# A change to a kernel

A Trainium2 kernel in Tile. Each change is traced through the code before it is run; then its result is given, and at the end why.

## The inputs

From the reference program:

~~~python
D_MODEL = 1024
BATCH = 1
SEQ = 512
DEPTH = 2
CHUNK = 64
N_META = 16
N_A_LAYERS = DEPTH // 2
N_B_LAYERS = DEPTH - N_A_LAYERS
D_RNN = 3 * D_MODEL // 2
N_LRU_BLOCKS = 16
LRU_BLOCK = D_RNN // N_LRU_BLOCKS
LRU_C = 8.0
CONV_A_WIDTH = 4
N_FOX_HEADS = 16
FOX_HEAD_DIM = D_MODEL // N_FOX_HEADS
Q_BLOCK = 128
D_FF = ((8 * D_MODEL // 3 + 255) // 256) * 256
CONV_F_WIDTH = 3
DN_ALPHA = (2 * DEPTH) ** 0.25
DN_BETA = (8 * DEPTH) ** -0.25
LN_EPS = 1e-5
kernel_name = "yoco_rglru_fox_convffn_deepnorm"
_drawn_inputs = setup_inputs
def setup_inputs(seed: int = 0) -> dict:
    key = jax.random.key(seed)
    ks = jax.random.split(key, 24)
    f32 = jnp.float32
    d = D_MODEL
    def nrm(k, shape, scale):
        return jax.random.normal(k, shape, f32) * scale
    u = jax.random.uniform(ks[9], (N_A_LAYERS, D_RNN), f32, 0.9, 0.999)
    a0 = u ** (1.0 / LRU_C)
    lam = jnp.log(a0) - jnp.log1p(-a0)
    kv_w = jnp.concatenate([
        nrm(ks[11], (d, d), d ** -0.5),
        nrm(ks[12], (d, d), d ** -0.5 * DN_BETA),
        nrm(ks[13], (d, N_FOX_HEADS), d ** -0.5),
    ], axis=1)
    return {
        "x": nrm(ks[0], (BATCH, SEQ, d), 1.0),
        "meta": nrm(ks[1], (N_META, d), 1.0),
        "a_w_in": nrm(ks[2], (N_A_LAYERS, d, 2 * D_RNN), d ** -0.5),
        "a_conv_w": nrm(ks[3], (N_A_LAYERS, CONV_A_WIDTH, D_RNN), CONV_A_WIDTH ** -0.5),
        "a_conv_b": nrm(ks[4], (N_A_LAYERS, D_RNN), 0.02),
        "a_w_r": nrm(ks[5], (N_A_LAYERS, N_LRU_BLOCKS, LRU_BLOCK, LRU_BLOCK), LRU_BLOCK ** -0.5),
        "a_b_r": nrm(ks[6], (N_A_LAYERS, D_RNN), 0.02),
        "a_w_i": nrm(ks[7], (N_A_LAYERS, N_LRU_BLOCKS, LRU_BLOCK, LRU_BLOCK), LRU_BLOCK ** -0.5),
        "a_b_i": nrm(ks[8], (N_A_LAYERS, D_RNN), 0.02),
        "a_lambda": lam,
        "a_w_out": nrm(ks[10], (N_A_LAYERS, D_RNN, d), D_RNN ** -0.5 * DN_BETA),
        "kv_w": kv_w,
        "kv_f_b": jax.random.uniform(ks[14], (N_FOX_HEADS,), f32, 1.0, 4.0),
        "b_w_in": nrm(ks[15], (N_B_LAYERS, d, 2 * d), d ** -0.5),
        "b_w_out": nrm(ks[16], (N_B_LAYERS, d, d), d ** -0.5 * DN_BETA),
        "f_w_in": nrm(ks[17], (DEPTH, d, 2 * D_FF), d ** -0.5),
        "f_conv_w": nrm(ks[18], (DEPTH, CONV_F_WIDTH, 2 * D_FF), CONV_F_WIDTH ** -0.5),
        "f_conv_b": nrm(ks[19], (DEPTH, 2 * D_FF), 0.02),
        "f_w_out": nrm(ks[20], (DEPTH, D_FF, d), D_FF ** -0.5 * DN_BETA),
        "ln1_g": 1.0 + nrm(ks[21], (DEPTH, d), 0.02),
        "ln1_b": nrm(ks[22], (DEPTH, d), 0.02),
        "ln2_g": 1.0 + nrm(ks[23], (DEPTH, d), 0.02),
        "ln2_b": nrm(jax.random.fold_in(key, 99), (DEPTH, d), 0.02),
    }
def setup_inputs(seed=0):
    import zlib
    import numpy as np
    out = dict(_drawn_inputs(seed))
    spreads = {}
    factors = {'a_b_r': 64.0,
     'a_b_i': 58.895,
     'kv_f_b': 166.704,
     'f_conv_b': 6.282,
     'kv_w': 3.006,
     'b_w_in': 4.486,
     'b_w_out': 3.584}
    for name, (base, spread) in spreads.items():
        noise = np.random.default_rng([zlib.crc32(name.encode()), seed]).standard_normal(out[name].shape)
        drawn = base * np.exp(spread * noise) if base else spread * noise
        out[name] = __import__('jax').numpy.asarray(drawn.astype(out[name].dtype))
    for name, factor in factors.items():
        out[name] = (out[name] * factor).astype(out[name].dtype)
    return out
~~~

## The kernel

This version passes the check below. Parts that the changes do not touch are left out, as marked.

~~~python
import math
from contextlib import ExitStack
import concourse.bass as bass
import concourse.tile as tile
from concourse import mybir
from concourse._compat import with_exitstack
F32 = mybir.dt.float32
F32R = mybir.dt.float32r
AF = mybir.ActivationFunctionType
ALU = mybir.AluOpType
AX = mybir.AxisListType
D, SEQ, META = 1024, 512, 16
T = SEQ + META
RNN, FF, HEADS, HD = 1536, 2816, 16, 64
KD, KR, KF = D // 128, RNN // 128, FF // 128
ALPHA = 4.0 ** 0.25
EPS = 1e-5
PAD = 4
SLOT = PAD + T
NG, NL = 45, 3
AHEAD, EARLY, URGENT = 50, 200, 200
BEFORE = "g0 g0 g1 g1"
SUMMED = "p1 p1"
STARTED = "v1 p1 p1"
PLAN = [
    "- v1 v1 v1", "v1 p2 p2 p2", "g2 p2 g2 -", "p3 p3 p3 p3", "- g3 g3 p4", "p4 g4 p4 p4", "v2 v2 v2 v2", "v2 g4 p5 p5",
    "p5 p5 g5 g5", "p6 p6 p6 p6", "v3 v3 v3 v3+p7", "v3 g6 p7 p7", "p7 - g6 g7", "g7 e e e", "e e e e", "- e e e"]
LRU_W = 960
LRU_AT = {"00": 0, "11": 128, "22": 256, "2": 384, "1": 416, "mid": 544, "12": 672, "10": 704, "mid lo": 832}
ORDER = "R3 R4 R5 S0 L0 R6 S1 R7 R8 L1 R9 S2 R10 R11 L2 G0 S3 G1 L3 G2 F0 F1 F2 G3 F3 " \
    "G4 F4 G5 F5 G6 F6 G7 G8 G9 F7 F8 F9 G10 F10 G11 F11"
P_ACW, P_ACB, P_BR, P_BI, P_LAM = 0, 48, 60, 72, 84
P_FC = 96
P_LN = P_FC + 2 * 4 * 44
NPRM = P_LN + 2 * 4 * 8
class Slot:
    def __init__(self, ap):
        self.f, self.r = ap.bitcast(F32), ap.bitcast(F32R)
class Memory:
    def __init__(self, pool, n, name):
        self.pool, self.idle, self.count, self.name = pool, list(range(n)), 0, name
    def take(self, dtype):
        p = Place()
        p.owner, p.i = self, self.idle.pop(0)
        self.count += 1
        p.ap = self.pool.tile([128, 2 * SLOT], dtype, tag=f"{self.name}{p.i}", bufs=1, name=f"{self.name}_{self.count}")
        p.slots = [Slot(p.ap[:, :SLOT]), Slot(p.ap[:, SLOT:])]
        return p
class Place:
    def __getitem__(self, j):
        return self.slots[j]
    def free(self):
        self.owner.idle.append(self.i)
@with_exitstack
def trunk(ctx: ExitStack, tc: tile.TileContext, d, out):
    nc = tc.nc
    const = ctx.enter_context(tc.tile_pool(name="const", bufs=1))
    psum = ctx.enter_context(tc.tile_pool(name="psum", bufs=1, space=bass.MemoryType.PSUM))
    mem, loads = Memory(const, NG, "g"), Memory(const, NL, "l")
    turn, reserved = [0], set()
    def fresh_bank(i):
        return psum.tile([128, 512], F32, tag=f"b{i}", bufs=1, name="bank")
    def bank():
        while turn[0] % 8 in reserved:
            turn[0] += 1
        turn[0] += 1
        return fresh_bank((turn[0] - 1) % 8)
    prm = const.tile([128, NPRM], F32, name="prm")
    cst = const.tile([128, 272], F32, name="cst")
    small = const.tile([128, 176], F32, name="small")
    shifts = const.tile([128, 2 * KD], F32, name="shifts")
    ones = const.tile([128, 128], F32, name="ones")
    fb = const.tile([128, HEADS], F32, name="fb")
    ident, tri = cst[:, 0:128], cst[:, 128:256]
    eps = small[:, 36:37]
    def col(i):
        return prm[:, i:i + 1]
    line, late = [None], [None]
    def kept(x, engine):
        if line[0]:
            tc.stamp_issue_order_token(x.ins, line[0] + engine)
        return x
    def tt(eng, o, a, b, op):
        return kept(eng.tensor_tensor(o, a, b, op=op), "v" if eng is nc.vector else "p")
    def stt(o, a, s, b, op0, op1):
        return kept(nc.vector.scalar_tensor_tensor(o, in0=a, scalar=s, in1=b, op0=op0, op1=op1), "v")
    def act(o, i, f, order=None, **k):
        x = nc.scalar.activation(o, i, f, **k)
        if order:
            tc.stamp_issue_order_token(x.ins, order)
            return x
        return kept(x, "a")
    def in_line(f):
        def run(*a, **k):
            line[0] = "norm"
            x = f(*a, **k)
            line[0] = None
            return x
        return run
    class Weights:
        def __init__(self, ap, per=8, width=128, pool=None, pool_step=1, soon=AHEAD):
            self.ap, self.per, self.width, self.pool, self.pool_step, self.soon = ap, per, width, pool, pool_step, soon
            self.live = {}
        def lows(self, n):
            by_pool = self.pool is not None and n >= self.pool and (n - self.pool) % self.pool_step == 0
            return nc.gpsimd if by_pool else nc.vector
        def get(self, i, engine=None):
            n = i // self.per
            if n not in self.live:
                w = self.per * self.width
                raw, hi, lo = loads.take(F32), mem.take(F32R), mem.take(F32R)
                with tc.high_priority(EARLY):
                    nc.sync.dma_start(raw.ap[:, :w], self.ap[n])
                with tc.high_priority(self.soon):
                    line[0] = late[0]
                    kept(nc.scalar.copy(hi.ap[:, :w], raw.ap[:, :w]), "a")
                    tt(engine or self.lows(n), lo.ap[:, :w], raw.ap[:, :w], hi.ap[:, :w].bitcast(F32), ALU.subtract)
                    line[0] = None
                raw.free()
                self.live[n] = hi, lo
            hi, lo = self.live[n]
            s = slice((i % self.per) * self.width, (i % self.per + 1) * self.width)
            return hi.ap[:, s], lo.ap[:, s]
        def ahead(self, n):
            for i in range(n):
                self.get(i * self.per)
        def drop(self, upto):
            for n in sorted(self.live):
                if (n + 1) * self.per <= upto:
                    for p in self.live.pop(n):
                        p.free()
    def mm(ps, w, x, first, last):
        nc.tensor.matmul(ps, lhsT=w, rhs=x, start=first, stop=last)
    def turned(ps, x):
        nc.tensor.transpose(ps, x, ident[:x.shape[0], :x.shape[0]])
    def project(ps, W, base, xs, cols, n=None, k0=0, between={}):
        n = n or len(xs)
        for k, x in enumerate(xs, k0):
            if k in between:
                between[k]()
            wh, wl = W.get(base + k)
            xh, xl = x[0].r[:, cols], x[1].r[:, cols]
            mm(ps, wh, xh, k == 0, False)
            mm(ps, wh, xl, False, False)
            mm(ps, wl, xh, False, k == n - 1)
    def project_all(units, xs, between={}):
        n = len(xs)
        for k, x in enumerate(xs):
            if k in between:
                between[k]()
            for ps, W, base, cols in units:
                project(ps, W, base, [x], cols, n, k)
    def split(p, src, cols, rows=slice(0, 128), func=AF.Copy, **k):
        act(p[0].r[rows, cols], src, AF.Copy)
        tt(nc.vector, p[1].r[rows, cols], src, p[0].f[rows, cols], ALU.subtract)
    def split_half(p, src, cols):
        act(p[0].r[:, cols], src, AF.Copy, scale=0.5)
        stt(p[1].r[:, cols], src, 0.5, p[0].f[:, cols], ALU.mult, ALU.subtract)
    def tok(a, n):
        return slice(PAD + a, PAD + a + n)
    A = slice(PAD, SLOT)
# ... lines 162 to 165 left out
    for _ in range(11):
        nc.tensor.matmul(warm[:, 0:128], lhsT=ones, rhs=ones, start=True, stop=True)
    xs, x32 = [], [mem.take(F32) for _ in range(KD // 2)]
    W_rec0, W_rec = Weights(d["w_rec0"], per=3, pool=4), Weights(d["w_rec"], pool=1, pool_step=2)
    for k in range(KD):
        p = mem.take(F32R)
        for s in (p[0], p[1]):
            nc.gpsimd.memset(s.f[:, :PAD], 0.0)
        xs.append(p)
    for k in range(KD):
        w = x32[k // 2][k % 2].f[:, A]
        with tc.high_priority(EARLY):
            nc.sync.dma_start(w, d["x"][k])
        W_rec0.get(3 * k)
        with tc.high_priority(AHEAD):
            split(xs[k], w, A)
        if k == 3:
            nc.sync.dma_start(prm, d["prm"])
    def log1p_series(o, e, t1, t2):
        nc.vector.tensor_scalar(t1, e, 2.0, None, op0=ALU.add)
        nc.vector.reciprocal(t2, t1)
        tt(nc.vector, t1, e, t2, ALU.mult)
        tt(nc.vector, t2, t1, t1, ALU.mult)
        nc.vector.tensor_scalar(o, t2, 1.0 / 15.0, None, op0=ALU.mult)
        for n in (13, 11, 9, 7, 5, 3):
            stt(o, o, 1.0 / n, t2, ALU.add, ALU.mult)
        stt(o, o, 1.0, t1, ALU.add, ALU.mult)
        nc.vector.tensor_scalar(o, o, 2.0, None, op0=ALU.mult)
    m8, p4 = small[:, 0:12], small[:, 12:24]
    def decay_rates():
        lam = prm[:, P_LAM:P_LAM + KR]
        w0, w1, w2, w3 = (small[:, 40 + 12 * i:52 + 12 * i] for i in range(4))
        act(w0, lam, AF.Abs)
        act(w0, w0, AF.Exp, scale=-1.0)
        log1p_series(w3, w0, w1, w2)
        nc.vector.tensor_scalar(w1, lam, -1.0, 0.0, op0=ALU.mult, op1=ALU.max)
        tt(nc.vector, w1, w1, w3, ALU.add)
        nc.vector.tensor_scalar(m8, w1, -8.0, None, op0=ALU.mult)
        nc.vector.tensor_scalar(p4, w1, 4.0, None, op0=ALU.mult)
        nc.sync.dma_start(cst, d["cst"])
        nc.sync.dma_start(fb, d["fb"])
    def norm_shifts():
        for i in range(2):
            b = prm[:, P_LN + 32 * i + 8:P_LN + 32 * i + 16]
            nc.vector.tensor_scalar(shifts[:, KD * i:KD * i + KD], b, ALPHA, None, op0=ALU.mult)
    class Norm:
        open = shifted = None
        short = False
        def __init__(self, old, old32, halves, layer, which, tail, keep=True):
            self.old, self.old32, self.halves, self.tail, self.keep = old, old32, halves, tail, keep
            self.base = P_LN + (layer * 4 + which * 2) * 8
            self.rp, self.banks, self.script = None, {}, "fff|fm|f|f|f|fsss|fsss|fsssssssss".split("|")
        def r(self, m, c):
            return self.rp[m // 2][m % 2].f[:, c]
        def add(self, m, h, ps, first, final):
            t0, n = self.halves[h]
            c = tok(t0, n)
            if self.rp is None:
                self.rp = self.old32 or [mem.take(F32) for _ in range(KD // 2)]
            r = self.r(m, c)
            early = KD - self.tail
            if final and m >= early:
                in_line(self.late)(m, h, c, ps[:, :n])
                return
            if first and self.old32:
                stt(r, self.old32[m // 2][m % 2].f[:, c], ALPHA, ps[:, :n], ALU.mult, ALU.add)
            elif first:
                hi, lo = self.old[m].slots
                stt(r, lo.f[:, c], ALPHA, ps[:, :n], ALU.mult, ALU.add)
                stt(r, hi.f[:, c], ALPHA, r, ALU.mult, ALU.add)
            else:
                self.take(r, m, ps[:, :n])
            if not final:
                return
            if m == 0 and h == 0:
                self.S, self.Q, self.X = mem.take(F32), mem.take(F32), mem.take(F32)
            S, s = self.S[0].f[:, c], self.S[1].f[:, c]
            if m == 1:
                tt(nc.gpsimd, S, self.r(0, c), r, ALU.add)
            elif 1 < m < early:
                tt(nc.vector if m == early - 1 else nc.gpsimd, S, S, r, ALU.add)
        def begin_all(self, m):
            if self.rp is None:
                self.rp = [mem.take(F32) for _ in range(KD // 2)]
            for t0, n in self.halves:
                c = tok(t0, n)
                r = self.r(m, c)
                hi, lo = self.old[m].slots
                nc.gpsimd.tensor_tensor(r, hi.f[:, c], lo.f[:, c], op=ALU.add)
                nc.gpsimd.tensor_scalar(r, r, ALPHA, 0.0, op0=ALU.mult, op1=ALU.add)
        def take(self, r, m, ps):
            if self.shifted is None:
                tt(nc.vector, r, r, ps, ALU.add)
            else:
                i = KD * self.shifted + m
                stt(r, r, shifts[:, i:i + 1], ps, ALU.add, ALU.add)
        def sum(self, m, h, ps):
            t0, n = self.halves[h]
            self.take(self.r(m, tok(t0, n)), m, ps[:, :n])
        def late(self, m, h, c, ps):
            r, S = self.r(m, c), self.S[0].f[:, c]
            self.take(r, m, ps)
            tt(nc.vector, S, S, r, ALU.add)
            self.square(m, h, c)
        def center(self, h, first):
            for _ in self.centred(h, first):
                pass
        def centred(self, h, first=False):
            t0, n = self.halves[h]
            c = tok(t0, n)
# ... lines 276 to 278 left out
            def begin():
                mean = bank()[:, :n]
                mm(mean, ones, S, True, True)
                act(s, mean, AF.Copy, scale=KD / early)
                stt(S, s, -float(early), S, ALU.mult, ALU.add)
            @in_line
            def one(k):
                r = self.r(k, c)
                if k < early or not first:
                    tt(nc.vector, r, r, s, ALU.subtract)
                elif self.old32:
                    stt(r, self.old32[k // 2][k % 2].f[:, c], ALPHA, s, ALU.mult, ALU.subtract)
                else:
                    hi, lo = self.old[k].slots
                    stt(r, lo.f[:, c], ALPHA, s, ALU.mult, ALU.subtract)
                    stt(r, hi.f[:, c], ALPHA, r, ALU.mult, ALU.add)
                if k < early:
                    self.square(k, h, c)
            begin()
            yield
            for k in range(KD):
                one(k)
                yield
            in_line(act)(small[:, 38:39], self.X[1].f[:, c.start:c.start + 1], AF.Sqrt)
        def square(self, m, h, c):
            r, q = self.r(m, c), self.Q[0].f[:, c]
            e = nc.vector if m >= KD - self.tail or self.short and h else nc.gpsimd
            if m == 0:
                act(q, r, AF.Square)
            else:
                x = (self.X[0], self.X[1], self.Q[1])[m % 3].f[:, c]
                act(x, r, AF.Square)
                tt(e, q, q, x, ALU.add)
        def places(self, h):
            n = self.halves[h][1]
            blocks = -(-n // 128)
            w = -(-n // blocks // 32) * 32
            return w, [min(i * w, n - w) for i in range(blocks)]
        def its_bank(self, i, h):
            if h == 0 and i not in self.banks:
                b = bank()
                self.banks[i] = (turn[0] - 1) % 8
                return b
            return fresh_bank(self.banks[i])
        @in_line
        def measure(self, h):
            t0 = self.halves[h][0]
            w, at = self.places(h)
            B = len(at)
            self.shift = self.its_bank(0, h)
            ps = self.shift[:, 496:]
            for q, src in enumerate((self.S[0], self.Q[0])):
                for i, o in enumerate(at):
                    mm(ps[:w, 4 * q + i:4 * q + i + 1], src.f[:, PAD + t0 + o:PAD + t0 + o + w], ones[:, 0:1], True, True)
            few = small[:, 144 + 16 * h:160 + 16 * h]
            sh, v = few[:w, 0:B], few[:w, 4:4 + B]
            kept(nc.vector.tensor_copy(sh, ps[:w, 0:B]), "v")
            tt(nc.vector, v, sh, sh, ALU.mult)
            tt(nc.vector, v, ps[:w, 4:4 + B], v, ALU.subtract)
            act(v, v, AF.Sqrt, bias=eps[:w])
            self.v = v
        def spread(self, h, new):
            chunk = in_line(self.chunk)
            yield in_line(self.begin)(h)
            for m in range(KD):
                yield chunk(h, m, new)
            yield in_line(self.lows)()
        def begin(self, h):
            t0, n = self.halves[h]
            c = tok(t0, n)
            w, at = self.places(h)
            kept(nc.vector.reciprocal(self.v, self.v), "v")
            few = small[:, 144 + 16 * h:160 + 16 * h]
            self.rstd = self.its_bank(1, h)
            for o, x in ((self.shift, few[:w, 0:4]), (self.rstd, few[:w, 4:8])):
                for i, a in enumerate(at):
                    mm(o[:, a:a + w], x[:, i:i + 1].broadcast_to([w, 128]), ident[:w, :w], True, True)
            s = self.S[1].f[:, c]
            if not self.short:
                act(s, self.shift[:, :n], AF.Copy)
            act(self.Q[0].f[:, c], self.rstd[:, :n], AF.Copy)
            for m in range(KD):
                r = self.r(m, c)
                if m < 3 or self.short:
                    tt(nc.vector, r, r, self.shift[:, :n], ALU.subtract)
                else:
                    tt(nc.gpsimd, r, r, s, ALU.subtract)
        def chunk(self, h, m, new):
            t0, n = self.halves[h]
            c = tok(t0, n)
            r = self.r(m, c)
            g, b = col(self.base + m), col(self.base + 8 + m)
            stt(r, r, g, self.rstd[:, :n] if m < 2 else self.Q[0].f[:, c], ALU.mult, ALU.mult)
            p = new[m]
            act(p[0].r[:, c], r, AF.Identity, bias=b)
            self.lows()
            self.open = p[1].r[:, c], r, b, p[0].f[:, c], ALU.add, ALU.subtract
        def lows(self):
            if self.open:
                stt(*self.open)
            self.open = None
        def fresh(self):
            new = []
            for m in range(KD):
                p = mem.take(F32R)
                for s in p.slots:
                    nc.gpsimd.memset(s.f[:, :PAD], 0.0)
                new.append(p)
            return new
        def close(self):
            keep = self.keep
            for p in ([] if keep else self.rp) + [self.S, self.Q, self.X]:
                p.free()
            return self.rp if keep else None
    class LastNorm(Norm):
        def sums(self, h, parts, first, last):
            t0, n = self.halves[h]
            w, at = self.places(h)
            if first:
                self.stat, self.shift = [bank() for _ in range(2)], bank()
            for ps, x in zip(self.stat, parts):
                for i, o in enumerate(at):
                    start, stop = first and (last or i == 0), last and (first or i == len(at) - 1)
                    mm(ps[:w, i:i + 1], x.f[:, PAD + t0 + o:PAD + t0 + o + w], ones[:, 0:1], start, stop)
            mm(self.shift[:, :n], ones, parts[0].f[:, tok(t0, n)], first, last)
        @in_line
        def measure(self, h, parts=None):
            t0, n = self.halves[h]
            w, at = self.places(h)
            B = len(at)
            self.sums(h, parts or (self.S[0], self.Q[0]), not parts, True)
            few = small[:, 144 + 16 * h:160 + 16 * h]
            sh, v = few[:w, 0:B], few[:w, 4:4 + B]
            kept(nc.vector.tensor_copy(sh, self.stat[0][:w, 0:B]), "v")
            tt(nc.vector, v, sh, sh, ALU.mult)
            tt(nc.vector, v, self.stat[1][:w, 0:B], v, ALU.subtract)
            act(v, v, AF.Sqrt, bias=eps[:w])
            act(self.S[1].f[:, tok(t0, n)], self.shift[:, :n], AF.Copy)
            self.v = v
        def begin(self, h):
            t0, n = self.halves[h]
            c = tok(t0, n)
            w, at = self.places(h)
            kept(nc.vector.reciprocal(self.v, self.v), "v")
            self.rstd = bank()
            for i, a in enumerate(at):
                mm(self.rstd[:, a:a + w], self.v[:, i:i + 1].broadcast_to([w, 128]), ident[:w, :w], True, True)
            for m in range(KD):
                r = self.r(m, c)
                if m < 3:
                    tt(nc.vector, r, r, self.shift[:, :n], ALU.subtract)
                else:
                    tt(nc.gpsimd, r, r, self.S[1].f[:, c], ALU.subtract)
        def chunk(self, h, m, new):
            t0, n = self.halves[h]
            c = tok(t0, n)
            r = self.r(m, c)
            o = slice(t0 - META, t0 - META + n)
            stt(r, r, col(self.base + m), self.rstd[:, :n], ALU.mult, ALU.mult)
            act(r, r, AF.Identity, bias=col(self.base + 8 + m))
            if h == 1 and m >= 6:
                nc.sync.dma_start(out[m][:, o], r)
            elif m % 2:
                pair = self.rp[m // 2].ap.rearrange("p (s x) -> p s x", s=2)
                nc.sync.dma_start(out[m - 1:m + 1].rearrange("s p x -> p s x")[:, :, o], pair[:, :, c])
    def out_products(W, base, ins, norm, m, h, held={}, between={}, get=bank):
        K = len(ins)
        t0, n = norm.halves[h]
        if (m, h) in held:
            ps, k, b = held[m, h]
            reserved.remove(b)
        else:
            ps, k = get(), 0
        project(ps[:, :n], W, base + m * K, ins[k:], tok(t0, n), K, k, between)
        if h == 1:
            W.drop(base + (m + 1) * K)
        return ps
    def out_unit(W, base, ins, norm, m, h, first, final, held={}, between={}, get=bank):
        norm.add(m, h, out_products(W, base, ins, norm, m, h, held, between, get), first, final)
    def out_hold(W, base, ins, K, norm, m, h):
        t0, w = norm.halves[h]
        ps = bank()
        reserved.add((turn[0] - 1) % 8)
        project(ps[:, :w], W, base + m * K, ins, tok(t0, w), K)
        return ps, len(ins), (turn[0] - 1) % 8
    def out_last(W, base, ins, norm, first, following, held={}):
        cut = KD - norm.tail
        for m in range(cut):
            for h in range(2):
                out_unit(W, base, ins, norm, m, h, first, True, held)
        for V, n in following:
            V.ahead(n)
        norm.center(0, first)
        K = len(ins)
        for m in range(cut, KD):
            with tc.high_priority(URGENT):
                out_unit(W, base, ins, norm, m, 0, first, True, held)
            if m == cut:
                norm.center(1, first)
        norm.new = new = norm.fresh()
        norm.steps = [norm.spread(i, new) for i in range(2)]
        def step(n):
            for _ in range(n):
                next(norm.steps[0])
        hooks = {cut: {K - 1: lambda: norm.measure(0)}, cut + 1: {3: lambda: step(1), K - 1: lambda: step(2)}}
        for m in range(cut, KD):
            with tc.high_priority(URGENT):
                out_unit(W, base, ins, norm, m, 1, first, True, {}, hooks.get(m, {}))
                if m > cut and m < KD - 1:
                    step(1)
        for p in ins + (norm.old if first and not norm.old32 else []):
            p.free()
        return new
    def out_short(parts, norm, following, held):
        cut, norm.short = KD - norm.tail, True
        for m in range(cut):
            if m < 4:
                following.get(m * KD, nc.gpsimd if m % 2 else nc.vector)
            for h in range(2):
                out_unit(*parts[m], norm, m, h, False, True, held)
        norm.center(0, False)
        with tc.high_priority(URGENT):
            for m in range(cut, KD):
                out_unit(*parts[m], norm, m, 0, False, True, held)
            norm.banks = {0: 2, 1: 3}
            reserved.update(norm.banks.values())
            norm.center(1, False)
        norm.new = norm.fresh()
        norm.steps = [norm.spread(i, norm.new) for i in range(2)]
        def step(n):
            for _ in range(n):
                next(norm.steps[0])
        hooks = {cut: {5: lambda: norm.measure(0)}, cut + 1: {3: lambda: step(1)}}
        for m in range(cut, KD):
            with tc.high_priority(URGENT):
                out_unit(*parts[m], norm, m, 1, False, True, {}, hooks.get(m, {}))
                if m == cut + 1:
                    step(2)
        reserved.clear()
        turn[0] = 4
        norm.script = "f|f|fm|f|fs|fs|fss|ssssss".split("|")
        for p in parts[KD - 1][2]:
            p.free()
        return norm.new
    def out_end(W, base, ins, norm, held):
        cut = KD - norm.tail
        last = KD - 1
        norm.steps = [norm.spread(i, None) for i in range(2)]
        with tc.high_priority(URGENT):
            for h in range(2):
                for m in range(KD):
                    between = {}
                    if h and m == last:
                        between[len(ins) - 1] = lambda: norm.sums(1, (norm.S[0], norm.Q[0]), True, False)
                    ps = out_products(W, base, ins, norm, m, h, held, between)
                    if m == cut:
                        norm.center(h, False)
                    if h and m == last:
                        in_line(norm.sum)(m, h, ps)
                    else:
                        norm.add(m, h, ps, False, True)
                    if h and m == 0:
                        norm.measure(0)
                    elif h:
                        next(norm.steps[0], None)
                        next(norm.steps[0], None)
            x = (norm.X[0], norm.X[1], norm.Q[1])[last % 3]
            c = tok(*norm.halves[1])
            in_line(act)(x.f[:, c], norm.r(last, c), AF.Square)
            norm.measure(1, (norm.rp[last // 2][last % 2], x))
            for _ in norm.steps[1]:
                pass
    def rest(norm):
        first, second = norm.steps
        moves = {"f": lambda: next(first, None), "s": lambda: next(second, None),
                 "m": lambda: norm.measure(1)}
        def before(k):
            late[0] = "norm"
            with tc.high_priority(URGENT):
                for move in norm.script[k]:
                    moves[move]()
        return {k: lambda k=k: before(k) for k in range(KD)}
    HALVES = [(0, 272), (272, 256)]
    NEED = [(14, 258), (272, 256)]
    used = {}
    def gbank(first, n):
        used[first] = used.get(first, -1) + 1
        return fresh_bank(first + used[first] % n)
    W_lru, W_gate = Weights(d["w_lru"], per=1, width=LRU_W, pool=0), Weights(d["w_gate"], soon=20)
    xc, ax, stacks = [], [], {}
    def stack(g):
        x0, x1, x2 = xc[3 * g:3 * g + 3]
        p, e = mem.take(F32R), mem.take(F32R)
        first, second, ends = p[0], p[1], e[0]
        f0, f1, f2 = (ax[3 * g + i][1].f for i in range(3))
        stacks[g] = p, e
        def high(o, to, x, of):
            nc.gpsimd.tensor_scalar(o.r[to, A], x[of, A], 1.0, 0.0, op0=ALU.mult, op1=ALU.add)
        def low(o, to, p, x, of):
            tt(nc.vector, o.r[to, A], x[of, A], p[0].f[of, A], ALU.subtract)
        r = [slice(32 * i, 32 * i + 32) for i in range(4)]
        top, bottom = slice(0, 64), slice(64, 128)
# ... lines 581 to 588 left out
    def recurrent_first():
        first = {}
        for k in range(KD):
            for m in range(3):
                for t0, n in HALVES:
                    if k == 0:
                        first[m, t0] = fresh_bank(len(first))
                    project(first[m, t0][:, :n + 4], W_rec0, 3 * k + m - k, xs[k:k + 1], slice(t0, t0 + n + 4), KD, k)
        W_rec0.drop(3 * KD)
        for m in range(3):
            recurrent_in(m, first)
    def recurrent_in(m, first=None):
# ... lines 601 to 603 left out
        for t0, n in HALVES:
# ... lines 605 to 611 left out
            for j in (2, 1, 0):
                stt(x.f[:, c], ps[:, j + 1:j + 1 + n], col(P_ACW + 12 * j + m), x.f[:, c], ALU.mult, ALU.add)
            with tc.high_priority(50):
                split(p, x.f[:, c], c)
        W_rec.drop((m - 2) * KD)
        xc.append(p)
        ax.append(q)
    def lru(g):
        gates = []
        for mc in range(3):
            m = 3 * g + mc
            ri = mem.take(F32)
            for gate, bias in ((0, P_BR), (1, P_BI)):
                wh, wl = W_lru.get(2 * g + gate)
                p, e = stacks[g]
                x, x1 = xc[3 * g + mc], xc[3 * g + 1]
                parts = {0: [(wh, "1", p[0]), (wl, "10", x1[0])], 1: [(wh, "mid", e[0]), (wl, "mid lo", e[0])],
                         2: [(wh, "2", p[1]), (wl, "12", x1[0])]}[mc]
                parts = [(wh, str(11 * mc).zfill(2), x[0]), (wh, str(11 * mc).zfill(2), x[1]), (wl, str(11 * mc).zfill(2), x[0])] + parts
                for t0, n in HALVES:
                    ps = gbank(4, 4)
                    c = tok(t0, n)
                    for i, (w, name, y) in enumerate(parts):
                        o = LRU_AT[name]
                        mm(ps[:, :n], w[:, o:o + 128], y.r[:, c], i == 0, i == len(parts) - 1)
                    act(ri[gate].f[:, c], ps[:, :n], AF.Sigmoid, bias=col(bias + m), order="lru")
            gates.append(ri)
# ... lines 639 to 649 left out
        for mc in range(3):
# ... lines 651 to 653 left out
            stt(r, a, 1.0, r, ALU.add, ALU.mult)
            tt(nc.gpsimd, i, i, x, ALU.mult)
            tt(nc.vector, r, r, i, ALU.mult)
            nc.vector.tensor_tensor_scan(x, a, r, initial=0.0, op0=ALU.mult, op1=ALU.add)
# ... lines 658 to 660 left out
    def gate_project(m):
        q = ax[m]
        for t0, n in HALVES:
            ps = gbank(0, 4)
            c = tok(t0, n)
            project(ps[:, :n], W_gate, m * KD, xs, c)
            if m < KR - 3:
                act(q[0].f[:, c], ps[:, :n], AF.Copy)
            else:
                act(q[0].f[:, c], ps[:, :n], AF.Gelu_apprx_tanh, order="lru")
        W_gate.drop((m + 1) * KD)
    def gate_finish(m):
        q, p = ax[m], mem.take(F32R)
        if m < KR - 3:
            act(q[0].f[:, A], q[0].f[:, A], AF.Gelu_apprx_tanh, order="lru")
        tt(nc.vector, q[1].f[:, A], q[0].f[:, A], q[1].f[:, A], ALU.mult)
        split(p, q[1].f[:, A], A)
        q.free()
        ps_in.append(p)
# ... lines 680 to 682 left out
    norm_shifts()
    for step in ORDER.split():
        steps[step[0]](int(step[1:]))
    for p in xs:
        p.free()
    W_fin = [Weights(d[f"w_fin{i}"]) for i in range(2)]
    W_aout, norm = Weights(d["w_aout"]), Norm(None, x32, HALVES, 0, 0, 2)
    held = {(0, i): out_hold(W_aout, 0, ps_in[:-1], KR, norm, 0, i) for i in range(2)}
    h = out_last(W_aout, 0, ps_in, norm, True, [(W_fin[0], 4)], held)
    def conv_ffn(layer, before, halves, norm, following):
        h, h32 = before.new, before.rp
        norm.old32, norm.shifted = h32, layer
        W, V = W_fin[layer], Weights(d[f"w_fout{layer}"])
# ... lines 696 to 698 left out
        def conv(m, v, half, ps):
            t0, n = halves[half]
            i = base + 22 * v + m
            x = ts[m][v].f[:, tok(t0, n)]
            act(x, ps[:, 2:n + 2], AF.Identity, scale=col(i + 88), bias=col(i + 132))
            stt(x, ps[:, 1:n + 1], col(i + 44), x, ALU.mult, ALU.add)
            stt(x, ps[:, 0:n], col(i), x, ALU.mult, ALU.add)
            if half == 1:
                W.drop((2 * m + v + 1) * KD)
        def part(m, v, half):
            t0, n = halves[half]
            ps = bank()
            return ps[:, :n + 2], W, (2 * m + v) * KD, slice(PAD + t0 - 2, PAD + t0 + n)
        def first_chunks():
            mv = [(m, v) for m in range(2) for v in range(2)]
            for half in range(2):
                units = [part(m, v, half) for m, v in mv]
                project_all(units, h, {} if half else rest(before))
                if half == 0:
                    for m in range(2):
                        ts[m] = mem.take(F32)
                for (m, v), u in zip(mv, units):
                    conv(m, v, half, u[0])
            before.close()
        def gated(m):
            t = ts[m]
            a, b = t[0].f[:, cols], t[1].f[:, cols]
            act(a, a, AF.Gelu_apprx_tanh)
            tt(nc.vector, b, a, b, ALU.mult)
            p = mem.take(F32R)
            split(p, b, cols)
            t.free()
            gs.append(p)
# ... lines 732 to 735 left out
        for m in range(2, KF):
# ... lines 737 to 744 left out
            if m == half_way:
                for k in range(KD):
                    for half in range(2):
                        out_unit(V, 0, gs, norm, k, half, True, False)
                for p in gs:
                    p.free()
# ... lines 751 to 754 left out
        if isinstance(norm, LastNorm):
            held = {(i, 0): out_hold(V, KD * half_way, gs[:-1], half_way, norm, i, 0) for i in range(2)}
            return out_end(V, KD * half_way, gs, norm, held)
        held = {(0, i): out_hold(V, KD * half_way, gs[:-1], half_way, norm, 0, i) for i in range(2)}
        return out_last(V, KD * half_way, gs, norm, False, following, held)
    W_v0, W_g = Weights(d["w_v0"], per=2, width=256 + HEADS, pool=0), Weights(d["w_g"], pool=1, pool_step=2, soon=30)
    W_k, W_q = Weights(d["w_k"], soon=30), Weights(d["w_q"], soon=80)
    after = Norm(None, None, HALVES, 0, 1, 2, keep=False)
    h = conv_ffn(0, norm, HALVES, after, [(W_v0, 4), (W_k, 1), (W_q, 1)])
    R = slice(0, HEADS)
# ... lines 765 to 768 left out
    nc.sync.dma_start(raw.ap[:, :SEQ], d["upto"])
    nc.gpsimd.tensor_scalar(upto, raw.ap[:, :SEQ], 1.0, 0.0, op0=ALU.mult, op1=ALU.add)
    raw.free()
    nc.gpsimd.memset(z[:, :HEADS], 0.0)
    def forget():
        act(e, z, AF.Abs)
        act(e, e, AF.Exp, scale=-1.0)
        log1p_series(lg, e, t1, t2)
        stt(z, z, 0.0, lg, ALU.min, ALU.subtract)
        hi, lo = lf.ap[:, 0:80], lf.ap[:, 80:160]
        act(hi, z, AF.Copy)
        tt(nc.vector, lo, z, hi.bitcast(F32), ALU.subtract)
    def forget_sums():
        for t0, n in HALVES:
# ... lines 783 to 785 left out
            for b, a, w in blocks:
                x = max(a, t0)
                u = min(x - a, SEQ - (t0 + n - x))
                for j in range(2):
                    i = 80 * j + HEADS * b
                    mm(ps[:, x - t0:], lf.ap[:w, i:i + HEADS], upto[:w, u:u + t0 + n - x], b == j == 0, j == 1 and b == blocks[-1][0])
            C = [cs[0].r[32 * i:32 * i + HEADS, c] for i in range(4)]
            act(C[0], ps, AF.Copy)
            tt(nc.vector, C[1], ps, cs[0].f[R, c], ALU.subtract)
            act(C[2], ps, AF.Copy, scale=-1.0)
            tt(nc.vector, C[3], cs[0].f[R, c], ps, ALU.subtract)
        lf.free()
        zf.free()
    sg, sg0 = [], const.tile([128, 8, 2], F32, name="sg0")
    def gate_unit(m, half, ps=None):
        t0, n = NEED[half]
        if m % 2 == 0 and half == 0:
            sg.append(mem.take(F32))
        c = tok(t0, n)
# ... lines 805 to 809 left out
        if half == 0:
            nc.gpsimd.tensor_copy(sg0[:, m, :], o[:, tok(14, 2)])
        else:
            W_g.drop((m + 1) * KD)
    W_v = Weights(d["w_v"], per=4, width=256, pool=2, soon=80)
    VT = [(0, 16)] + [(16 + 128 * i, 128) for i in range(4)]
    V = {}
    def value_weights(quarter, k):
        return W_v.get((quarter - 1) * KD + k) if quarter else W_v0.get(k)
    def value_part(quarter, ti, ps, k):
        n = VT[ti][1]
        c = tok(*VT[ti])
        wh, wl = value_weights(quarter, k)
        if ti:
            xh, xl = h[k][0].r[:, c], h[k][1].r[:, c]
            mm(ps, xh, wh, k == 0, False)
            mm(ps, xl, wh, False, False)
            mm(ps, xh, wl, False, k == KD - 1)
            return
        if k:
            mm(ps[:n], xm[:, 48 * k:48 * k + n], wl, False, False)
        mm(ps, xm[:, 48 * k:48 * k + 48], wh, k == 0, k == KD - 1)
        if not k:
            mm(ps[:n], xm[:, 48 * k:48 * k + n], wl, False, False)
    def value_place(quarter, ti, ps):
        w = 256 if quarter else 256 + HEADS
        return ps[:VT[ti][1] if ti else 48, :w]
    def value_done(quarter, ti, ps):
# ... lines 838 to 843 left out
        if ti == 0:
            if c0 == 0:
                nc.gpsimd.memset(v[0].f[0:80, :512], 0.0)
            room = mem.take(F32)
            x = room.ap[:META, :ps.shape[1]]
            act(x, ps[32:48], AF.Copy)
            tt(nc.vector, x, x, ps[:n], ALU.add)
            ps = x
            act(v[0].r[0:16, o], x[:, :256], AF.Copy)
            act(v[0].r[32:48, o], x[:, :256], AF.Copy)
            tt(nc.vector, v[0].r[64:80, o], x[:, :256], v[0].f[0:16, o], ALU.subtract)
        else:
            split(v, ps[:, :256], o)
# ... lines 857 to 865 left out
    def value_unit(quarter, ti):
        ps = value_place(quarter, ti, gbank(0, 2))
        for k in range(KD):
            value_part(quarter, ti, ps, k)
        value_done(quarter, ti, ps)
    nc.gpsimd.memset(xm.bitcast(F32), 0.0)
    QB, KB = [[mem.take(F32R) for _ in range(2)] for _ in range(2)]
    PM, MP = mem.take(F32R), mem.take(F32R)
    top, bottom = own = [slice(0, 64), slice(64, 128)]
    for p in QB + KB:
        for hp, s in enumerate(p.slots):
            if hp:
                nc.gpsimd.memset(s.f[top, :T], 0.0)
            nc.gpsimd.memset(s.f[64 - 64 * hp:68 - 64 * hp, :T], 1.0)
    nc.gpsimd.memset(MP[0].f[0:80, 0:32], 0.0)
    for s in PM.slots:
        nc.gpsimd.memset(s.f[0:80, :T], 0.0)
    rows = [slice(0, 68), slice(0, 128)]
    pairs = {}
    def pair_unit(j, which, half, ps=None):
# ... lines 886 to 890 left out
        W = W_q if which else W_k
# ... lines 892 to 896 left out
        hi = a[1]
        act(hi.r[:, c], ps[:, :n], AF.Copy, scale=0.125 if which else 1.0)
        if which:
            stt(lo.r[:, c], ps[:, :n], 0.125, hi.f[:, c], ALU.mult, ALU.subtract)
        else:
            tt(nc.vector, lo.r[:, c], ps[:, :n], hi.f[:, c], ALU.subtract)
        if half == 0:
            return
# ... lines 905 to 914 left out
    def pair_start(j):
        bias_rows(j)
        pair_unit(j, 0, 0)
    def bias_rows(j):
        for hp in range(2):
            r, o = 2 * j + hp, 64 - 64 * hp
            nc.sync.dma_start(QB[j % 2][hp].f[o + 2:o + 4, :T], cs[0].f[r:r + 33:32, A])
            nc.sync.dma_start(KB[j % 2][hp].f[o:o + 2, :T], cs[0].f[64 + r:97 + r:32, A])
    m0 = const.tile([2, HEADS, META], F32, name="m0")
    st0 = const.tile([2, 3, HEADS], F32, name="st0")
    heads = {}
    def scores(i):
        j, hp = i // 2, i % 2
        ka, qa, kb, qb = pairs[j][0], pairs[j][1], KB[j % 2], QB[j % 2]
        XY = mem.take(F32)
        Z = heads[i - 1][2] if hp else mem.take(F32)
        X, Y, Z0 = XY[0], XY[1], Z[hp]
        P = [None, X.f[:, 0:144], X.f[:, 144:416], Y.f[:, 0:400], Z0.f[:, 0:528]]
# ... lines 933 to 936 left out
        for ti, (t0, n) in ((4, VT[4]), (3, VT[3]), (2, VT[2]), (1, VT[1]), (0, (14, 2))):
            nk = t0 + n
            parts = [(0, nk)] if nk <= 512 else [(0, 240), (240, 288)]
            q1, q2 = qa[hp].r[:, t0:t0 + n], qb[hp].r[rows[hp], t0:t0 + n]
            sc = []
            for x, (k0, kn) in enumerate(parts):
                pb, c0 = place[ti, x]
                ps = pb[:n, c0:c0 + kn]
                ks = slice(k0, k0 + kn)
                mm(ps, q1, ka[hp].r[:, ks], True, False)
                mm(ps, q2, kb[hp].r[rows[hp], ks], False, True)
                if ti and k0 + kn == nk:
                    dg = ps[:, kn - n:kn]
                    tt(nc.vector, dg, dg, tri[:n, :n], ALU.add)
                sc.append((ps, ks))
            if ti == 0:
                act(m0[:, i, :], sc[0][0], AF.Copy)
                break
            mx, sm, rc = st[:n, ti:ti + 1], st[:n, 8 + ti:9 + ti], st[:n, 16 + ti:17 + ti]
            mx2, sm2 = st[:n, 5:6], st[:n, 13:14]
            nc.vector.tensor_reduce(mx, sc[0][0], axis=AX.X, op=ALU.max, negate=True)
            if len(sc) > 1:
                nc.vector.tensor_reduce(mx2, sc[1][0], axis=AX.X, op=ALU.max, negate=True)
                tt(nc.vector, mx, mx, mx2, ALU.min)
            act(P[ti][:, sc[0][1]], sc[0][0], AF.Exp, bias=mx, accum_out=sm)
# ... lines 962 to 964 left out
            nc.vector.reciprocal(rc, sm)
            nc.gpsimd.tensor_scalar(P[ti], P[ti], rc, 0.0, op0=ALU.mult, op1=ALU.add)
            if ti > 2:
                yield
# ... lines 969 to 972 left out
    def weigh_early(i):
        P = heads[i][0]
# ... lines 975 to 986 left out
    def weigh_meta(i):
        P, pm = heads[i][0], PM[i % 2]
        bm = gbank(5, 3)
        for ti in range(1, 5):
            turned(bm[0:16, (ti - 1) * 128:ti * 128], P[ti][:, 0:16])
        act(pm.r[0:16, 0:512], bm[0:16, :], AF.Copy)
        act(pm.r[64:80, 0:512], bm[0:16, :], AF.Copy)
        tt(nc.vector, pm.r[32:48, 0:512], bm[0:16, :], pm.f[0:16, 0:512], ALU.subtract)
    def weigh_late(i):
        P, E3 = heads[i][0], heads[i][5][i % 2]
        b3 = gbank(5, 3)
        for ti in range(3, 5):
            turned(b3[:, (ti - 3) * 128:(ti - 2) * 128], P[ti][:, 272:400])
        act(E3.r[:, 0:256], b3[:, :256], AF.Copy)
        tt(nc.vector, E3.r[:, 256:512], b3[:, :256], E3.f[:, 0:256], ALU.subtract)
        heads[i][1].free()
        if i % 2:
            heads[i][2].free()
    og = []
    def mix(i):
# ... lines 1007 to 1012 left out
        for ti, ph, pl in ((1, E1[0].r[:, 0:512], E1[1].r[:, 0:512]), (2, E2[0].r[:, 0:384], E2[1].r[:, 0:384]),
                           (4, E2[0].r[:, 384:512], E2[1].r[:, 384:512]), (3, e3[:, 0:256], e3[:, 256:512])):
            vh, vl = (s.r[:, vc] for s in V[ti, ch].slots)
            ot = o[:, (ti - 1) * 128:]
            mm(ot[:, :ph.shape[1]], vh, ph, ti == 1, False)
            mm(ot[:, :ph.shape[1]], vh, pl, False, False)
            mm(ot[:, :ph.shape[1]], vl, ph, False, False)
        mm(o, V[0, ch][0].r[0:80, vc], PM[hp].r[0:80, 0:512], False, True)
        s_out = sg[j // 2][j % 2].f
        x = s_out[own[hp], PAD + META:]
# ... lines 1023 to 1035 left out
    def meta_softmax(heads):
        n = len(heads)
        hb = [2, n, META]
        x = m0[:, heads[0]:heads[0] + n, :]
        a, b, c = (st0[:, i, heads[0]:heads[0] + n] for i in range(3))
        tt(nc.vector, x, x, cst[0:2, 256:272].unsqueeze(1).broadcast_to(hb), ALU.add)
        nc.vector.tensor_reduce(a, x, axis=AX.X, op=ALU.max)
        tt(nc.vector, x, x, a.unsqueeze(2).broadcast_to(hb), ALU.subtract)
        act(x, x, AF.Exp)
        nc.vector.tensor_reduce(b, x, axis=AX.X, op=ALU.add)
        nc.vector.reciprocal(c, b)
        tt(nc.vector, x, x, c.unsqueeze(2).broadcast_to(hb), ALU.mult)
    def meta_weigh(heads):
        ps = gbank(5, 3)
        for i in heads:
            turned(ps[0:16, 2 * i:2 * i + 2], m0[:, i, :])
        pm, c = MP[0], slice(2 * heads[0], 2 * heads[-1] + 2)
        act(pm.r[0:16, c], ps[0:16, c], AF.Copy)
        act(pm.r[64:80, c], ps[0:16, c], AF.Copy)
        tt(nc.vector, pm.r[32:48, c], ps[0:16, c], pm.f[0:16, c], ALU.subtract)
    def meta_mix(heads):
        ps = gbank(5, 3)
        for i in heads:
            j = i // 2
            mm(ps[:, 2 * i:2 * i + 2], V[0, j // 4][0].r[0:80, (j % 4) * 128:(j % 4) * 128 + 128], MP[0].r[0:80, 2 * i:2 * i + 2], True, True)
        js = slice(heads[0] // 2, heads[-1] // 2 + 1)
        for hp in range(2):
            o = ps[own[hp], 0:32].rearrange("p (j x q) -> p j x q", x=2, q=2)[:, js, hp, :]
            x = sg0[own[hp], js]
            stt(x, x, 1.0, o, ALU.add, ALU.mult)
    def meta_rows(j):
        split_half(og[j], sg0[:, j, :], tok(14, 2))
    W_bout = [Weights(d[f"w_bout{i}"], per) for i, per in enumerate((6, 5, 8))]
    norm, held = Norm(h, None, NEED, 1, 0, 3), {}
    def early_unit(m, half):
        out_unit(W_bout[0], 0, og[:6], norm, m, half, True, False, get=lambda: gbank(0, 2))
    def hold(m):
        held[m, 0] = out_hold(W_bout[2], -5 * KD, og[:6], KD, norm, m, 0)
    def unit(f, *a):
        return lambda: f(*a)
    tasks = {f"v{q}": [unit(value_unit, q, ti) for ti in range(5)] for q in range(1, 4)}
    for j in range(KD):
# ... lines 1078 to 1080 left out
    def run(names):
        for name in names:
            tasks[name].pop(0)()
# ... lines 1084 to 1096 left out
        for ti, ps in zip(tiles, vs):
# ... lines 1098 to 1104 left out
    for k in range(KD):
        for i in range(2):
            nc.gpsimd.tensor_scalar(xm[:, 48 * k + 32 * i:48 * k + 32 * i + META], h[k][i].f[:, tok(0, META)], 1.0, 0.0, op0=ALU.mult, op1=ALU.add)
    value_unit(0, 0)
    W_k.get(KD)
    forget()
    run(BEFORE.split())
    forget_sums()
    bias_rows(0)
    run(SUMMED.split())
    step = scores(0)
    late[0] = None
    for name in STARTED.split():
        next(step, None)
        run([name])
    for _ in step:
        pass
    batches = range(0, 12), range(12, 16)
    for i in range(HEADS):
        now = PLAN[i].split()
        step = scores(i + 1) if i < HEADS - 1 else iter(range(3))
        now = [[x for x in part.split("+") if x != "-"] for part in now]
        batch = batches[i == HEADS - 1] if i in (11, HEADS - 1) else None
# ... lines 1128 to 1131 left out
        run(now[0])
        next(step)
        if i == 14:
            norm.begin_all(5)
# ... lines 1136 to 1140 left out
        run(now[1])
        next(step)
        weigh_late(i)
        if batch:
            meta_mix(batch)
        run(now[2])
        next(step)
        if i == 14:
            norm.begin_all(6)
# ... lines 1150 to 1152 left out
        if i == HEADS - 1:
            turn[0] = 2
            hold(5)
            W_bout[2].get(2 * KD)
        mix(i)
    hold(6)
# ... lines 1159 to 1162 left out
    for p in h:
        p.free()
    out_short([(W_bout[1], 0, og[6:])] * 5 + [(W_bout[2], -5 * KD, og)] * 3, norm, W_fin[1], held)
    halves = [(META, 256), (272, 256)]
    conv_ffn(1, norm, halves, LastNorm(None, None, halves, 1, 1, 4, keep=False), [])
def _tiles(w, order=None):
    k, m = w.shape
    return w.reshape(k // 128, 128, m // 128, 128).transpose(2, 0, 1, 3)
def _pack(t, per=8):
    n, p, c = t.shape
    return t.reshape(n // per, per, p, c).transpose(0, 2, 1, 3).reshape(n // per, p, per * c)
def _cols(v):
    return v.reshape(-1, 128).T
# ... lines 1176 to 1232 left out
def kernel(**inputs):
# ... lines 1234 to 1236 left out
    arrays = _layout({k: _np.asarray(v) for k, v in inputs.items()})
    nc = _bacc.Bacc("TRN2", target_bir_lowering=False, num_devices=1)
    aps = {k: nc.dram_tensor(k + "_d", v.shape, mybir.dt.from_np(v.dtype), kind="ExternalInput").ap() for k, v in arrays.items()}
    out = nc.dram_tensor("out_d", (KD, 128, SEQ), F32, kind="ExternalOutput").ap()
    with tile.TileContext(nc) as tc:
        with tc.manual_schedule(engines={mybir.EngineType.PE}):
            trunk(tc, aps, out)
    r = _run(nc, [{k + "_d": v for k, v in arrays.items()}], core_ids=[0])
# ... lines 1245 to 1247 left out
~~~

## The check

Each version is built for the chip and then run in the instruction-level simulator with its race detector on. The run must end, and the outputs must be finite and agree with the reference within bounds. A version can fail by a data race, a semaphore race, a deadlock, NaN or inf, wrong values, a read of memory that it has not written, or a refusal by the build. The simulator fills memory that was never written with NaN and refuses most reads of bytes that still belong to an earlier tile. Tile gives a tile its slot at its first write; tiles of one tag take their slots in the order in which the code first writes them, while other ready work may be reordered; a deadlock over slots is found when the kernel is built.

## Change 1, to the kernel above

~~~diff
--- before.py
+++ after.py
@@ -354,12 +354,11 @@
                 for i, a in enumerate(at):
                     mm(o[:, a:a + w], x[:, i:i + 1].broadcast_to([w, 128]), ident[:w, :w], True, True)
             s = self.S[1].f[:, c]
-            if not self.short:
-                act(s, self.shift[:, :n], AF.Copy)
+            act(s, self.shift[:, :n], AF.Copy)
             act(self.Q[0].f[:, c], self.rstd[:, :n], AF.Copy)
-            for m in range(KD):
+            for m in range(2 if self.short else KD):
                 r = self.r(m, c)
-                if m < 3 or self.short:
+                if m < 3:
                     tt(nc.vector, r, r, self.shift[:, :n], ALU.subtract)
                 else:
                     tt(nc.gpsimd, r, r, s, ALU.subtract)
@@ -368,6 +367,8 @@
             c = tok(t0, n)
             r = self.r(m, c)
             g, b = col(self.base + m), col(self.base + 8 + m)
+            if self.short and m > 1:
+                tt(nc.vector, r, r, self.S[1].f[:, c], ALU.subtract)
             stt(r, r, g, self.rstd[:, :n] if m < 2 else self.Q[0].f[:, c], ALU.mult, ALU.mult)
             p = new[m]
             act(p[0].r[:, c], r, AF.Identity, bias=b)
@@ -492,14 +493,15 @@
     def out_short(parts, norm, following, held):
         cut, norm.short = KD - norm.tail, True
         for m in range(cut):
-            if m < 4:
-                following.get(m * KD, nc.gpsimd if m % 2 else nc.vector)
+            if m > 0:
+                following.get((m - 1) * KD, nc.vector if m % 2 else nc.gpsimd)
             for h in range(2):
                 out_unit(*parts[m], norm, m, h, False, True, held)
-        norm.center(0, False)
         with tc.high_priority(URGENT):
             for m in range(cut, KD):
                 out_unit(*parts[m], norm, m, 0, False, True, held)
+                if m == cut:
+                    norm.center(0, False)
             norm.banks = {0: 2, 1: 3}
             reserved.update(norm.banks.values())
             norm.center(1, False)
@@ -508,12 +510,12 @@
         def step(n):
             for _ in range(n):
                 next(norm.steps[0])
-        hooks = {cut: {5: lambda: norm.measure(0)}, cut + 1: {3: lambda: step(1)}}
+        hooks = {cut: {7: lambda: norm.measure(0)}, cut + 2: {1: lambda: step(1)}}
         for m in range(cut, KD):
             with tc.high_priority(URGENT):
                 out_unit(*parts[m], norm, m, 1, False, True, {}, hooks.get(m, {}))
-                if m == cut + 1:
-                    step(2)
+        with tc.high_priority(URGENT):
+            step(2)
         reserved.clear()
         turn[0] = 4
         norm.script = "f|f|fm|f|fs|fs|fss|ssssss".split("|")
~~~

### Trace

1. The hunks in order.
 - `begin` (Norm): the ScalarE copy of `self.shift` into `S[1]` becomes unconditional. With `short`, the subtraction loop covers only m = 0, 1.
 - `chunk`: with `short` and m > 1, VectorE subtracts `S[1].f[:, c]` from r.
 - `out_short`, first loop: `following.get` moves from m = 0..3 to m = 1..4, and the engine parity changes. The pool tags of these tiles are `g0` to `g44` and `l0` to `l2`.
 - `out_short`: `norm.center(0, False)` moves from before the half-0 tail loop to after `out_unit` of m == cut. It touches r, S, Q, X, one bank and a column of `small`.
 - Hooks: `measure(0)` goes from k = 5 to k = 7 of m = cut, and `step(1)` from m = cut+1, k = 3 to m = cut+2, k = 1.
 - `step(2)` moves to after the last loop, with the same priority.

2. `begin` and `chunk`: is every r[m] shifted exactly once? With `short`, m = 0 and 1 are shifted in `begin` from `self.shift`, and m = 2..7 in `chunk` from `S[1]`. The copy `act(s, self.shift[:, :n], AF.Copy)` writes exactly columns c of `S[1]`, and it is issued before any chunk runs. The operands of the new VectorE subtraction are fp32 in SBUF on 128 partitions, all starting at partition 0, so the quadrant hazard between two SBUF inputs that the Trainium skill describes for VectorE does not arise. For half 0 c is `tok(14, 258)` = columns 18..275; for half 1 `tok(272, 256)` = 276..531. The halves are disjoint. `close` frees S only after the last moves of `rest`. This holds.

3. `following.get`: m = 1, 2, 3, 4 gives (m-1)*8 = 0, 8, 16, 24, the same four groups as m*8 for m = 0..3. The engines are vector, gpsimd, vector, gpsimd, as before for n = 0..3. Both engines may read and write SBUF. Each call takes one l slot and two g slots, in the same order among themselves. No group is lost.

4. The moved `center(0, False)`: norm has tail 3, so cut = 8 - 3 = 5. The tail loop runs m = 5, 6, 7 for half 0. First trip, m = 5: `out_unit(*parts[m], norm, m, 0, False, True, held)` expands to `norm.add(m, h, out_products(...), first, final)`. The products of (5, 0) come from the bank held by `hold(5)`; k resumes at 6 and runs to 7.

5. Which branch does `add` take? final is True and m = 5 >= early = 5, so `in_line(self.late)(m, h, c, ps[:, :n])` runs at once, inside `out_unit`, before the `if m == cut` test reaches `center`. `late` does `self.take(r, m, ps)`, then S += r, then `self.square(m, h, c)`.

6. What does `square(5, 0, c)` touch? q is `self.Q[0].f[:, c]`. m is not 0, so x = `(self.X[0], self.X[1], self.Q[1])[5 % 3]`; 5 % 3 = 2, so x is `Q[1]`. The lines are `act(x, r, AF.Square)` and `tt(e, q, q, x, ALU.add)`, with e = VectorE because m >= 5. The second reads columns 18..275 of `Q[0]`.

7. Does anything write those columns of `Q[0]` earlier? Q is taken in `add` at m == 0, h == 0 by `self.S, self.Q, self.X = mem.take(F32), ...`, a fresh tile in a recycled g slot. For m = 0..4, `add` writes r and S only; it never calls `square`. The line that starts Q is `act(q, r, AF.Square)` for m == 0, reached through `one(0)` in `centred`, as `if k < early: self.square(k, h, c)`. The two or three head lines of `centred` are left out, but they run inside that generator, which `center(0)` drives only after this call. The `begin` of `spread`, which also writes `Q[0]`, comes later still. So no write precedes the read.

8. Could scheduling close it? VectorE's read at m = 5 precedes the ScalarE write from `one(0)` in program order. That write must stay behind the earlier read and write of the same bytes, so reordering cannot move the initialisation ahead. Priority cannot do so either. The read therefore happens on every schedule before Q's first proper value.

9. Is this an error at build instead? The tile gets its slot at `act(x, r, AF.Square)`, which writes `Q[1]`, the second half of the same place. The tile thus exists when VectorE reads `Q[0]`, and the bytes of its first half are unwritten under it. They belong to whatever tile last used that g slot, or were never written. The shapes and engine are legal.

10. How did the other callers order this? In `out_last`, `norm.center(0, first)` runs before the tail loop. In `out_end`, `out_products` of m == cut is taken first, then `norm.center(h, False)`, then `norm.add`. There, the accumulation follows centring. The new code puts the centring after the whole unit, add included.

11. Values, if the read were let through: `act(q, r, AF.Square)` of m = 0 would then overwrite `Q[0]`, losing r5 squared. S would hold six terms when `begin` takes the mean with the factor KD / early = 8/5 and subtracts 5 times s, while r5 is also centred later by `one(5)`. The variance and mean would both be wrong. This comes second.

12. Half 1: `center(1, False)` still runs before m = 5, h = 1, so that half starts `Q[0]` in columns 276..531 properly.

13. Hooks: parts[5] and parts[7] use `og`, K = 8, and half 1 has held = {}, so k runs 0..7; k = 7 and k = 1 both occur. At k = 7 of (5, 1) `measure(0)` follows all half-0 units. `step(1)` sits in m = 7, and `step(2)` gives chunks 0 and 1 before `reserved.clear()`. Banks 2 and 3 stay reserved from before `center(1)`. Three steps plus the seven f moves of `norm.script` make the ten yields of `spread`. The count agrees.

14. Weighing: the subtraction split, the weight groups and the hooks close. The moved `center(0)` makes `tt(e, q, q, x, ALU.add)` at m = 5, half 0 read `Q[0]` before any write under that tile, certain on every schedule, and it precedes the wrong-statistics effect. The forecast is a refused read of unwritten or stale-tile bytes.

Verdict before the run: it reads memory that it has not written, or goes out of bounds (chance of passing: 2 in 100).

### Result

The version read memory that it had not written, or went out of bounds.

~~~text
RuntimeError: Attempt to read data for sbuf tensor g_579_11561 (id: 752) accessed memory that's potentially conflicting with
  - g_566_11352 (line 46, id: 734)
~~~

## Trying a fix

Steps 5 to 7 found this fault. The refused tile `g_579_11561` (id 752) is likely `Q`, its unwritten half still counted to `g_566_11352` (id 734), an earlier tile. Centring must be emitted between the m == cut products and `add`, as `out_end` does.

~~~diff
--- before.py
+++ after.py
@@ -500,7 +500,8 @@
         with tc.high_priority(URGENT):
             for m in range(cut, KD):
-                out_unit(*parts[m], norm, m, 0, False, True, held)
+                ps = out_products(*parts[m], norm, m, 0, held)
                 if m == cut:
                     norm.center(0, False)
+                norm.add(m, 0, ps, False, True)
             norm.banks = {0: 2, 1: 3}
             reserved.update(norm.banks.values())
~~~

`one(0)` now starts `Q[0]`, and r5 is centred before `late(5, 0)` adds it to S and squares it. TensorE order and tile takes stay as in the failing version. The held bank 2 stays live through centring after leaving `reserved`; by count the mean takes bank 0, though left-out lines could shift that. The later hooks and the split subtraction run for the first time, but their counts close. A pass is likely. Chance of passing: 88 in 100.

The patched version passed the check.

The run confirms the order: with `norm.center(0, False)` between `out_products` and `norm.add`, the refused read is gone and the outputs agree; the patched version was not run on a chip. The patch cures the fault and keeps the change, with centring still after the (5, 0) products. That the mean takes bank 0 rests on left-out lines. The split subtraction, weight shift and hooks passed together, none tested alone.

## Why change 1 failed

The deciding rule, in the task's check, is that the simulator refuses most reads of bytes that still belong to an earlier tile. Before the change, `norm.center(0, False)` stood ahead of the tail loop and protected these lines. By the code a chip would be harmed too (not run): the m = 0 square overwrites the m = 5 sum, and S is off by one s.

The trace in hindsight. The forecast before the run of change 1 was right. Steps 5 to 8 decide it and hold. Step 9 placed the read in a tile that already holds its slot, which agrees with a message that names two g tiles. Recounted: 8 - 3 = 5, 5 % 3 = 2, columns 18..275, and 3 + 7 = 10 yields. Step 7 touched left-out head lines of `centred`, but they run only after the read. Step 11's second effect, six terms in S and a lost square, goes with the same edit, because `center(0)` now comes before the m = 5 `add`.

To carry over. When a change moves a call that starts an accumulator, such as `center`, past a unit in a loop, follow the unit's own final branch (`late`, `square`) and find the first write to every byte that branch reads, half by half of a shared tile.
